# A change to a kernel

A Trainium2 kernel in Tile for eight cores. Each change is traced through the code before it is run; then its result is given, and at the end why.

## The inputs

From the reference program:

~~~python
D_MODEL = 1024
BATCH = 1
SEQ = 256
DEPTH = 1
MLSTM_HEADS = 4
MLSTM_HEAD_DIM = 256
MLSTM_WIDTH = MLSTM_HEADS * MLSTM_HEAD_DIM
MLSTM_CONV = 4
MLSTM_CHUNK = 64
MOBA_HEADS = 8
MOBA_HEAD_DIM = 128
MOBA_WIDTH = MOBA_HEADS * MOBA_HEAD_DIM
MOBA_BLOCK = 256
MOBA_TOPK = 3
MOBA_Q_CHUNK = 32
NUM_BUCKETS = 32
REL_MAX_DISTANCE = 128
D_FF = 2816
FFN_CONV = 3
ALPHA = (2 * DEPTH) ** 0.25
BETA = (8 * DEPTH) ** -0.25
LN_EPS = 1e-5
SPLIT_SIZES = (MLSTM_WIDTH, MLSTM_WIDTH, MLSTM_WIDTH, MLSTM_WIDTH,
               MLSTM_HEADS, MLSTM_HEADS,
               MOBA_WIDTH, MOBA_WIDTH, MOBA_WIDTH,
               D_MODEL, D_MODEL)
N_IN = 4 * MLSTM_WIDTH + 2 * MLSTM_HEADS + 3 * MOBA_WIDTH + 2 * D_MODEL
MLSTM_V_START = 2 * MLSTM_WIDTH
MLSTM_F_START = 4 * MLSTM_WIDTH + MLSTM_HEADS
MOBA_V_START = 4 * MLSTM_WIDTH + 2 * MLSTM_HEADS + 2 * MOBA_WIDTH
kernel_name = "hybrid_mlstm_moba_convffn_deepnorm"
~~~

The reference program's inputs, by name, type and shape, before any split over the cores:

~~~text
x: bfloat16 [1, 256, 1024]
w_in: bfloat16 [1, 1024, 9224]
b_in: bfloat16 [1, 9224]
conv_qk: bfloat16 [1, 4, 2048]
mlstm_norm: bfloat16 [1, 1024]
rel_bias: bfloat16 [32, 8]
w_branch_a: bfloat16 [1, 1024, 1024]
w_branch_b: bfloat16 [1, 1024, 1024]
w_out: bfloat16 [1, 1024, 1024]
ln1_g: bfloat16 [1, 1024]
ln1_b: bfloat16 [1, 1024]
w_up: bfloat16 [1, 1024, 5632]
conv_ffn: bfloat16 [1, 3, 5632]
w_down: bfloat16 [1, 2816, 1024]
ln2_g: bfloat16 [1, 1024]
ln2_b: bfloat16 [1, 1024]
~~~

## The kernel

This version passes the check below.

~~~python
import math
import ml_dtypes
import numpy as np
import concourse.bass as bass
import concourse.tile as tile
from concourse import mybir
BF = mybir.dt.bfloat16
F32 = mybir.dt.float32
ALU = mybir.AluOpType
ACTF = mybir.ActivationFunctionType
AX = mybir.AxisListType
ET = mybir.EngineType
GROUPS = [list(range(8))]
ALPHA = 2.0 ** 0.25
EPS = 1e-5
NEG = -1.0e30
OFF_Q, OFF_K, OFF_V, OFF_O, OFF_IF = 0, 1024, 2048, 3072, 4096
OFF_QB, OFF_KB, OFF_VB, OFF_GA, OFF_GB = 4104, 5128, 6152, 7176, 8200
FT = [(0, 128), (128, 128), (256, 96)]
def input_shard_spec():
    all8 = ("core_a", "core_b", "hbm")
    return {
        "mlstm_norm": (None, ("core_a", "core_b")),
        "rel_bias": (None, all8),
        "w_branch_a": (None, None, all8),
        "w_branch_b": (None, None, all8),
        "w_out": (None, None, all8),
        "w_down": (None, all8, None),
    }
def _onehot():
    n = np.arange(256, dtype=np.float32)
    nf = np.maximum(n, 16).astype(np.float32)
    large = 16 + (np.log(nf / np.float32(16)) / np.float32(math.log(8.0)) * np.float32(16)).astype(np.int32)
    large = np.minimum(large, 31)
    bucket = np.where(n < 16, n.astype(np.int32), large)
    t = np.zeros((33, 384), dtype=np.float32)
    for j in range(384):
        if j <= 255:
            t[bucket[255 - j], j] = 1.0
        else:
            t[32, j] = NEG
    return t.astype(ml_dtypes.bfloat16)
def kernel(tc: tile.TileContext, ins: dict, outs: list) -> None:
    nc = tc.nc
    V, S, G, PE, SP = nc.vector, nc.scalar, nc.gpsimd, nc.tensor, nc.sync
    x = ins["x"].rearrange("b s d -> (b s) d")
    w_in = ins["w_in"].rearrange("b d n -> (b d) n")
    b_in = ins["b_in"]
    out = outs[0].rearrange("b s d -> (b s) d")
    onehot_d = nc.inline_tensor(_onehot(), name="t5_onehot")
    with (
        tc.sbuf_pool(name="sb", bufs=1) as sb,
        tc.psum_pool(name="ps", bufs=7) as pp,
        tc.psum_pool(name="pd_", bufs=1) as dp,
        tc.manual_schedule(engines={ET.PE, ET.SP, ET.Activation, ET.DVE}),
    ):
        def st(shape, dt, name):
            return sb.tile(shape, dt, name=name)
        def bank(dt=F32):
            return pp.tile([128, 512 if dt == F32 else 1024], dt, name="bank", tag="bank")
        x_sb = st([128, 2, 1024], BF, "x_sb")
        for kk in range(2):
            S.dma_start(out=x_sb[:, :, kk * 512:(kk + 1) * 512], in_=x.rearrange("(t p) d -> p t d", p=128)[:, :, kk * 512:(kk + 1) * 512])
        w3 = w_in.rearrange("(k p) n -> p k n", p=128)
        S.preload_act_table_set("natural_log_exp_and_others")
        bif = st([128, 8], BF, "bif")
        S.dma_start(out=bif[:], in_=b_in[:, OFF_IF:OFF_IF + 8].partition_broadcast(128))
        wz = st([128, 512], BF, "wz")
        V.memset(wz[:], 0.0)
        pid_v = V.partition_id()
        head_v, half_v = pid_v // 2, pid_v % 2
        pid_s = SP.partition_id()
        head_s = pid_s // 2
        def wload(name, off, n):
            t = st([128, 8, n], BF, name)
            SP.dma_start(out=t[:], in_=w3[:, :, bass.ds(off, n)])
            return t
        def after(dma, prev):
            tc.add_manual_dep(dma.ins, prev.ins.name, mybir.DependencyInfo(mybir.DependencyClass.Sync, mybir.DependencyReason.DATA), reason="load behind exchange")
        wk = st([128, 8, 256], BF, "wk")
        for k0 in (0, 4):
            SP.dma_start(out=wk[:, k0:k0 + 4], in_=w3[:, k0:k0 + 4, bass.ds(head_s * 256 + OFF_K, 256)])
        cqo = st([8, 256], BF, "cqo")
        SP.dma_start(out=cqo[:], in_=ins["conv_qk"].rearrange("b t (a c) -> (b t a) c", c=1024)[:, bass.ds(head_s * 256, 256)])
        brow1 = st([128, 4, 256], BF, "brow1")
        V.memset(brow1[:], 0.0)
        SP.dma_start(out=brow1[0:1], in_=b_in[:, 0:4096].rearrange("b (a c) -> b a c", c=1024)[:, :, bass.ds(head_s * 256, 256)])
        w_if = st([128, 8, 8], BF, "w_if")
        SP.dma_start(out=w_if[:], in_=w3[:, :, OFF_IF:OFF_IF + 8])
        wq = wload("wq", head_s * 256 + OFF_Q, 256)
        brow2 = st([128, 5, 128], BF, "brow2")
        V.memset(brow2[:], 0.0)
        SP.dma_start(out=brow2[0:1], in_=b_in[:, 4104:9224].rearrange("b (a c) -> b a c", c=1024)[:, :, bass.ds(pid_s * 128, 128)])
        wkb = wload("wkb", pid_s * 128 + OFF_KB, 128)
        wo = wload("wo", head_s * 256 + OFF_O, 256)
        wv = wload("wv", head_s * 256 + OFF_V, 256)
        wqb = wload("wqb", pid_s * 128 + OFF_QB, 128)
        dum = dp.tile([128, 512], F32, name="dum")
        def warm(n, cols=256):
            for _ in range(n):
                PE.matmul(dum[:, 0:cols], lhsT=wz[:, 0:128], rhs=wz[:, 0:cols], start=True, stop=True)
        ident = st([128, 128], BF, "ident")
        G.memset(ident[:], 1.0)
        G.affine_select(ident[:], ident[:], [[-1, 128]], ALU.is_equal, 0.0, base=0, channel_multiplier=1)
        rb33 = st([33, 1], BF, "rb33")
        V.memset(rb33[:], 1.0)
        G.dma_start(out=rb33[0:32, :], in_=ins["rel_bias"][:, :])
        onehot = st([33, 384], BF, "onehot")
        G.dma_start(out=onehot[:], in_=onehot_d[:, :])
        xT = st([128, 8, 259], BF, "xT")
        V.memset(xT[:, :, 0:3], 0.0)
        kpre = st([128, 2, 259], BF, "kpre")
        V.memset(kpre[:, :, 0:3], 0.0)
        ones_b = st([128, 128], BF, "ones_b")
        V.memset(ones_b[:], 1.0)
        half_b = st([128, 1], BF, "half_b")
        V.memset(half_b[:], 0.5)
        ones_f = st([128, 128], F32, "ones_f")
        V.memset(ones_f[:], 1.0)
        warm(5, 512)
        zeros = st([128, 256], BF, "zeros")
        V.memset(zeros[:], 0.0)
        neghalf = st([128, 2], F32, "neghalf")
        V.memset(neghalf[:], -0.5)
        onesp = st([128, 259], BF, "onesp")
        V.memset(onesp[:], 1.0)
        V.memset(onesp[:, 0:3], 0.0)
        vm = st([128, 2, 257], BF, "vm")
        V.memset(vm[:, :, 256:257], 1.0)
        ub = st([128, 2, 3, 258], BF, "ub")
        V.memset(ub[:, :, :, 0:2], 0.0)
        cu = st([128, 2, 352], BF, "cu")
        V.memset(cu[:], 0.0)
        mrw = st([128, 256], BF, "mrw")
        V.memset(mrw[:], 0.0)
        ident_f = st([128, 128], F32, "ident_f")
        V.tensor_copy(ident_f[:], ident[:])
        pid_g = G.partition_id()
        tri_f = st([128, 128], F32, "tri_f")
        G.affine_select(tri_f[:], ones_f[:], [[1, 128]], ALU.is_ge, 0.0, base=0, channel_multiplier=-1)
        maskt = st([128, 384], BF, "maskt")
        G.affine_select(maskt[:], wz[:, 0:384], [[1, 384]], ALU.is_ge, NEG, base=-128, channel_multiplier=-1)
        cf_r = st([3, 2, 352], BF, "cf_r")
        G.dma_start(out=cf_r[:], in_=ins["conv_ffn"].rearrange("b t (a f) -> (b t) a f", a=2)[:, :, bass.ds(pid_g * 352, 352)])
        ln1_r = st([16, 128], BF, "ln1_r")
        G.dma_start(out=ln1_r[0:8, :], in_=ins["ln1_g"].rearrange("b (n p) -> (b n) p", p=128))
        G.dma_start(out=ln1_r[8:16, :], in_=ins["ln1_b"].rearrange("b (n p) -> (b n) p", p=128))
        anti = st([128, 128], BF, "anti")
        G.affine_select(anti[:], ones_b[:], [[1, 128]], ALU.is_equal, 0.0, base=-127, channel_multiplier=1)
        gain = st([128, 256], BF, "gain")
        G.dma_start(out=gain[:], in_=ins["mlstm_norm"][:, :].partition_broadcast(128))
        for kk in range(2):
            for t in range(2):
                p = bank(BF)
                for k in range(4):
                    PE.transpose(p[:, k * 128:(k + 1) * 128], x_sb[:, t, (kk * 4 + k) * 128:(kk * 4 + k + 1) * 128], ident[:])
                eng = S.copy if kk == 0 and t == 1 else V.tensor_copy
                eng(xT[:, kk * 4:kk * 4 + 4, 3 + t * 128:3 + (t + 1) * 128], p[:, 0:512].rearrange("p (k t) -> p k t", k=4))
        kT = st([128, 2, 256], BF, "kT")
        qpre = st([128, 2, 131], BF, "qpre")
        qT = st([128, 2, 128], BF, "qT")
        tk = st([128, 2, 256], F32, "tk")
        tq = st([128, 2, 128], F32, "tq")
        cvp = {}
        kps = [bank(), bank()]
        def kproj(ct, k0, k1):
            p = kps[ct]
            for k in range(k0, k1):
                PE.matmul(p[:, 0:256], lhsT=wk[:, k, ct * 128:(ct + 1) * 128], rhs=xT[:, k, 3:259], start=(k == 0), stop=(k == 7))
        def kconv(ct):
            p2 = bank()
            for j in range(4):
                PE.matmul(p2[:, 0:256], lhsT=dg[:, 1, ct, j], rhs=kpre[:, ct, j:j + 256], start=(j == 0), stop=(j == 3))
            S.activation(tk[:, ct], p2[:, 0:256], ACTF.Tanh, scale=0.5)
            cvp[1, ct] = p2
        def kfin(ct):
            V.scalar_tensor_tensor(kT[:, ct], tk[:, ct], 1.0, cvp[1, ct][:, 0:256], ALU.add, ALU.mult)
        def qproj(ct):
            p = bank()
            for k in range(8):
                PE.matmul(p[:, 0:131], lhsT=wq[:, k, ct * 128:(ct + 1) * 128], rhs=xo[:, k, :], start=(k == 0), stop=(k == 7))
            V.scalar_tensor_tensor(qpre[:, ct], oneso[:], qbias[:, ct:ct + 1], p[:, 0:131], ALU.mult, ALU.add)
        def qconv(ct):
            p2 = bank()
            for j in range(4):
                PE.matmul(p2[:, 0:128], lhsT=dg[:, 0, ct, j], rhs=qpre[:, ct, j:j + 128], start=(j == 0), stop=(j == 3))
            S.activation(tq[:, ct], p2[:, 0:128], ACTF.Tanh, scale=0.5)
            cvp[0, ct] = p2
        def qfin(ct):
            V.scalar_tensor_tensor(qT[:, ct], tq[:, ct], 1.0, cvp[0, ct][:, 0:128], ALU.add, ALU.mult)
        xo = st([128, 8, 131], BF, "xo")
        fp = bank()
        def fproj(i):
            for k in range(8):
                PE.matmul(fp[:, i * 8:(i + 1) * 8], lhsT=xT[:, k, 3 + i * 128:3 + (i + 1) * 128], rhs=w_if[:, k, :], start=(k == 0), stop=(k == 7))
        V.tensor_copy(xo[:], xT[:, :, bass.ds(half_v * 128, 131)])
        kproj(0, 0, 4)
        kproj(1, 0, 4)
        tb = bank(BF)
        for ct in range(2):
            PE.transpose(tb[:, ct * 8:ct * 8 + 8], cqo[:, ct * 128:(ct + 1) * 128], ident[0:8, 0:8])
        bo = bank()
        for c in range(2):
            PE.matmul(bo[:, c:c + 1], lhsT=brow1[:, 1, c * 128:(c + 1) * 128], rhs=ones_b[:, 0:1], start=True, stop=True)
            PE.matmul(bo[:, 2 + c:3 + c], lhsT=brow1[:, 0, c * 128:(c + 1) * 128], rhs=ones_b[:, 0:1], start=True, stop=True)
        kproj(0, 4, 8)
        fproj(0)
        fproj(1)
        kproj(1, 4, 8)
        taps = st([128, 2, 4, 2], F32, "taps")
        V.tensor_copy(taps[:].rearrange("p c t a -> p (c t a)"), tb[:, 0:16])
        own = st([128, 8], F32, "own")
        V.tensor_copy(own[:, 0:2], bo[:, 0:2])
        qbias = st([128, 2], F32, "qbias")
        V.tensor_copy(qbias[:], bo[:, 2:4])
        S.activation(kpre[:, 0, 3:259], kps[0][:, 0:256], ACTF.Identity, bias=own[:, 0:1])
        S.activation(kpre[:, 1, 3:259], kps[1][:, 0:256], ACTF.Identity, bias=own[:, 1:2])
        dg = st([128, 2, 2, 4, 128], BF, "dg")
        def dgb(a, ct, eng):
            for j in range(4):
                eng.tensor_scalar(dg[:, a, ct, j], ident[:], taps[:, ct, j, a:a + 1], None, ALU.mult)
        dgb(0, 1, G)
        dgb(1, 0, V)
        fi = st([128, 2, 8], F32, "fi")
        for i in range(2):
            V.tensor_tensor(fi[:, i], fp[:, i * 8:(i + 1) * 8], bif[:], ALU.add)
        fo = st([128, 2, 2], F32, "fo")
        V.tensor_copy(fo[:, :, 1:2], fi[:, :, bass.ds(head_v + 4, 1)])
        ab = st([128, 2], F32, "ab")
        V.scalar_tensor_tensor(ab[:], fo[:, :, 1], -1.0, fo[:, :, 1], ALU.mult, ALU.max)
        S.activation(ab[:], ab[:], ACTF.Exp, scale=-1.0)
        S.activation(ab[:], ab[:], ACTF.Ln, bias=1.0)
        V.tensor_copy(fo[:, :, 0:1], fi[:, :, bass.ds(head_v, 1)])
        oneso = st([128, 131], BF, "oneso")
        V.tensor_copy(oneso[:], onesp[:, bass.ds(half_v * 128, 131)])
        dgb(0, 0, V)
        lf = st([128, 2], F32, "lf")
        V.scalar_tensor_tensor(lf[:], fo[:, :, 1], 0.0, ab[:], ALU.min, ALU.subtract)
        tc.keep_in_program_order(S.preload_act_table_set("exp_and_others"))
        rp = bank()
        PE.matmul(rp[0:1, 0:384], lhsT=rb33[:], rhs=onehot[:], start=True, stop=True)
        rr = st([1, 384], BF, "rr")
        dgb(1, 1, V)
        kconv(0)
        bo2 = bank()
        for c, row in enumerate((brow2[:, 1, :], brow2[:, 0, :], brow2[:, 3, :], brow2[:, 4, :], brow2[:, 2, :])):
            PE.matmul(bo2[:, c:c + 1], lhsT=row, rhs=half_b[:] if c in (2, 3) else ones_b[:, 0:1], start=True, stop=True)
        V.tensor_copy(own[:, 2:7], bo2[:, 0:5])
        qs = st([128, 1], F32, "qs")
        V.tensor_scalar(qs[:], own[:, 3:4], -(128.0 ** -0.5), None, ALU.mult)
        qproj(0)
        bp = bank()
        PE.matmul(bp[:, 0:2], lhsT=tri_f[:], rhs=lf[:], start=True, stop=False)
        PE.matmul(bp[:, 1:2], lhsT=ones_f[:], rhs=lf[:, 0:1], start=False, stop=True)
        bcol = st([128, 2], F32, "bcol")
        V.tensor_copy(bcol[:], bp[:, 0:2])
        acol = st([128, 2], F32, "acol")
        V.tensor_tensor(acol[:], fo[:, :, 0], bcol[:], ALU.subtract)
        adg = st([128, 2, 128], F32, "adg")
        for i in range(2):
            V.tensor_scalar(adg[:, i], ident_f[:], acol[:, i:i + 1], None, ALU.mult)
        qproj(1)
        kconv(1)
        arow = bank()
        for i in range(2):
            PE.matmul(arow[:, i * 128:(i + 1) * 128], lhsT=ones_f[:], rhs=adg[:, i], start=True, stop=True)
        S.mul(rr[:], rp[0:1, 0:384], -1.0)
        kfin(0)
        mrow = st([128, 256], F32, "mrow")
        V.tensor_tensor_scan(mrow[:], arow[:, 0:256], zeros[:], 0.0, ALU.max, ALU.max)
        qconv(0)
        wvb = wload("wvb", pid_s * 128 + OFF_VB, 128)
        wga = wload("wga", pid_s * 128 + OFF_GA, 128)
        hank = st([128, 256], BF, "hank")
        rap = rr[:]
        SP.dma_start(out=hank[:], in_=bass.AP(tensor=rap.tensor, offset=rap.offset, ap=[list(rap.ap[0]), [1, 128], [1, 256]]))
        wgb = wload("wgb", pid_s * 128 + OFF_GB, 128)
        w_a = st([128, 4, 2, 128], BF, "w_a")
        SP.dma_start(out=w_a[:], in_=ins["w_branch_a"].rearrange("b (h p j) d -> p (b h) j d", p=128, j=2))
        w_b = st([128, 8, 128], BF, "w_b")
        SP.dma_start(out=w_b[:], in_=ins["w_branch_b"].rearrange("b (p k) d -> p (b k) d", p=128))
        w_up = st([128, 8, 2, 352], BF, "w_up")
        wu3 = ins["w_up"].rearrange("b (k p) f -> p (b k) f", p=128)
        SP.dma_start(out=w_up[:, :, 0, :], in_=wu3[:, :, bass.ds(pid_s * 352, 352)])
        mo = st([128, 128], F32, "mo")
        V.tensor_copy(mo[:], mrow[:, bass.ds(half_v * 128, 128)])
        nbo = st([128, 1], F32, "nbo")
        V.tensor_scalar(nbo[:], bcol[:, bass.ds(half_v, 1)], -1.0, None, ALU.mult)
        qfin(0)
        msk = st([128, 2, 128], F32, "msk")
        kb = st([128, 256], BF, "kb")
        qb = st([128, 256], BF, "qb")
        p = bank()
        for k in range(8):
            PE.matmul(p[:, 0:256], lhsT=wkb[:, k, :], rhs=xT[:, k, 3:259], start=(k == 0), stop=(k == 7))
        qconv(1)
        for i in range(2):
            V.tensor_tensor(msk[:, 1 - i], maskt[:, bass.ds(half_v * 128 + (1 - i) * 128, 128)], mo[:], ALU.subtract)
        kfin(1)
        qfin(1)
        S.activation(kb[:], p[:, 0:256], ACTF.Identity, bias=own[:, 2:3])
        mp = bank()
        PE.matmul(mp[:, 0:1], lhsT=mo[:], rhs=ident_f[:, 0:1], start=True, stop=True)
        dfl = st([128, 1], F32, "dfl")
        dd = st([128, 2, 128], F32, "dd")
        for i in range(2):
            S.activation(dd[:, i], msk[:, 1 - i], ACTF.Exp, bias=acol[:, i:i + 1])
        S.activation(dfl[:], mp[:, 0:1], ACTF.Exp, bias=nbo[:], scale=-1.0)
        po = bank()
        for k in range(8):
            PE.matmul(po[:, 0:256], lhsT=xo[:, k, 3:131], rhs=wo[:, k, :], start=(k == 0), stop=False)
        PE.matmul(po[:, 0:256], lhsT=ones_b[:], rhs=brow1[:, 3, :], start=False, stop=True)
        og = st([128, 256], F32, "og")
        S.activation(og[:], po[:, 0:256], ACTF.Tanh, scale=0.5)
        g4 = st([128, 128], F32, "g4")
        G.memset(g4[:], 1.0 / 8)
        g4v = g4[:].rearrange("p (a b) -> p a b", b=8)
        G.affine_select(g4v, g4v, [[-8, 16], [0, 8]], ALU.is_ge, 0.0, base=0, channel_multiplier=1)
        G.affine_select(g4v, g4v, [[8, 16], [0, 8]], ALU.is_ge, 0.0, base=7, channel_multiplier=-1)
        adi = st([128, 2, 128], BF, "adi")
        a_hi = float(np.float32(ml_dtypes.bfloat16(2 * ALPHA)))
        G.tensor_scalar(adi[:, 0], ident[:], a_hi, None, ALU.mult)
        G.tensor_scalar(adi[:, 1], ident[:], 2 * ALPHA - a_hi, None, ALU.mult)
        pT = st([128, 2, 128], BF, "pT")
        for i in range(2):
            p = bank()
            for ct in range(2):
                PE.matmul(p[:, 0:128], lhsT=kT[:, ct, i * 128:(i + 1) * 128], rhs=qT[:, ct], start=(ct == 0), stop=(ct == 1))
            V.scalar_tensor_tensor(pT[:, i], p[:, 0:128], 1.0 / 64.0, dd[:, i], ALU.mult, ALU.mult)
        V.scalar_tensor_tensor(og[:], og[:], 1.0, gain[:], ALU.add, ALU.mult)
        tc2 = bank(BF)
        PE.transpose(tc2[:, 0:16], ln1_r[:], ident[0:16, 0:16])
        for a in range(2):
            for i, (f0, fn) in enumerate(FT):
                c0 = 16 + (a * 3 + i) * 4
                PE.transpose(tc2[0:fn, c0:c0 + 3], cf_r[:, a, f0:f0 + fn], ident[0:3, 0:3])
        cfc = st([128, 24], F32, "cfc")
        for a in range(2):
            for i, (f0, fn) in enumerate(FT):
                c0 = (a * 3 + i) * 4
                V.tensor_copy(cfc[0:fn, c0:c0 + 3], tc2[0:fn, 16 + c0:16 + c0 + 3])
        gbc = st([128, 8, 2], BF, "gbc")
        V.tensor_copy(gbc[:, :, 0], tc2[:, 0:8])
        V.tensor_copy(gbc[:, :, 1], tc2[:, 8:16])
        V.tensor_copy(own[:, 7:8], gbc[:, bass.ds(pid_v, 1), 0])
        xown = st([128, 256], BF, "xown")
        V.tensor_copy(xown[:], xT[:, bass.ds(pid_v, 1), 3:259].rearrange("p a t -> p (a t)"))
        gh = st([128, 1], F32, "gh")
        V.tensor_scalar(gh[:], own[:, 7:8], 0.5, None, ALU.mult)
        for i in range(2):
            p = bank()
            for k in range(8):
                PE.matmul(p[:, 0:256], lhsT=xT[:, k, 3 + i * 128:3 + (i + 1) * 128], rhs=wv[:, k, :], start=(k == 0), stop=False)
            PE.matmul(p[:, 0:256], lhsT=ones_b[:], rhs=brow1[:, 2, :], start=False, stop=True)
            S.copy(vm[:, i, 0:256], p[:, 0:256])
        pq_ = bank()
        pn = bank()
        for k in range(8):
            if k == 4:
                for i in range(2):
                    PE.matmul(pn[:, 0:257], lhsT=pT[:, i], rhs=vm[:, i, :], start=(i == 0), stop=(i == 1))
            PE.matmul(pq_[:, 0:256], lhsT=wqb[:, k, :], rhs=xT[:, k, 3:259], start=(k == 0), stop=(k == 7))
        dn = st([128, 4], F32, "dn")
        bst = st([128, 6], F32, "bst")
        V.tensor_scalar(dn[:, 0:1], pn[:, 256:257], -1.0, dfl[:], ALU.mult, ALU.max)
        V.bn_stats(bst[:], pn[:, 0:256])
        mv = st([128, 2], F32, "mv")
        V.tensor_tensor(dn[:, 0:1], dn[:, 0:1], pn[:, 256:257], ALU.max)
        V.bn_aggr(mv[:], bst[:])
        V.tensor_tensor(dn[:, 1:2], dn[:, 0:1], dn[:, 0:1], ALU.mult)
        V.scalar_tensor_tensor(dn[:, 2:3], dn[:, 1:2], EPS, mv[:, 1:2], ALU.mult, ALU.add)
        G.tensor_tensor(dn[:, 3:4], dn[:, 2:3], neghalf[:, 0:1], ALU.pow)
        yc = st([128, 256], F32, "yc")
        V.scalar_tensor_tensor(yc[:], pn[:, 0:256], mv[:, 0:1], og[:], ALU.subtract, ALU.mult)
        S.activation(qb[:], pq_[:, 0:256], ACTF.Identity, bias=qs[:], scale=-(128.0 ** -0.5))
        pe_ = st([128, 384], BF, "pe_")
        dsm = st([128, 2, 128], BF, "dsm")
        sm = st([128, 2, 3], F32, "sm")
        pt = st([128, 384], BF, "pt")
        vb = st([128, 2, 128], BF, "vb")
        def vbp(i):
            p = bank()
            for k in range(8):
                PE.matmul(p[:, 0:128], lhsT=xT[:, k, 3 + i * 128:3 + (i + 1) * 128], rhs=wvb[:, k, :], start=(k == 0), stop=(k == 7))
            return p
        def msoft(i):
            n = 128 * (i + 1)
            o0 = 128 * i
            sc = bank()
            PE.matmul(sc[:, 0:n], lhsT=qb[:, i * 128:(i + 1) * 128], rhs=kb[:, 0:n], start=True, stop=False)
            PE.matmul(sc[:, 0:n], lhsT=anti[:], rhs=hank[:, 256 - n:256], start=False, stop=True)
            return sc
        def msoft1(i, sc):
            n = 128 * (i + 1)
            o0 = 128 * i
            V.tensor_reduce(sm[:, i, 0:1], sc[:, 0:n], AX.X, ALU.min)
            S.activation(pe_[:, o0:o0 + n], sc[:, 0:n], ACTF.Exp, bias=sm[:, i, 0:1], scale=-1.0, accum_out=sm[:, i, 1:2])
        def msoft2(i):
            V.reciprocal(sm[:, i, 2:3], sm[:, i, 1:2])
            V.tensor_scalar(dsm[:, i], ident[:], sm[:, i, 2:3], None, ALU.mult)
        tg = st([128, 2, 256], F32, "tg")
        tgb = {}
        def tgate(a, w, k0, k1):
            if k0 == 0:
                tgb[a] = bank()
            for k in range(k0, k1):
                PE.matmul(tgb[a][:, 0:256], lhsT=w[:, k, :], rhs=xT[:, k, 3:259], start=(k == 0), stop=(k == 7))
            if k1 == 8:
                S.activation(tg[:, a], tgb[a][:, 0:256], ACTF.Tanh, scale=0.5, bias=own[:, 4 + a:5 + a])
        vp0 = vbp(0)
        S.copy(vb[:, 0], vp0[:, 0:128])
        sc0 = msoft(0)
        sc1 = msoft(1)
        vp1 = vbp(1)
        msoft1(0, sc0)
        msoft1(1, sc1)
        ya = st([128, 256], BF, "ya")
        V.tensor_scalar(ya[:], yc[:], dn[:, 3:4], 0.5, ALU.mult, ALU.mult)
        S.copy(vb[:, 1], vp1[:, 0:128])
        msoft2(0)
        msoft2(1)
        yt = bank(BF)
        yav = ya[:].rearrange("t (p j) -> t j p", j=2)
        tgate(0, wga, 0, 2)
        for j in range(2):
            PE.transpose(yt[:, j * 128:(j + 1) * 128], yav[:, j, :], ident[:])
        tgate(0, wga, 2, 4)
        tp = [bank(), bank()]
        PE.matmul(tp[0][:, 0:128], lhsT=pe_[:, 0:128], rhs=dsm[:, 0], start=True, stop=True)
        S.copy(pt[:, 0:128], tp[0][:, 0:128])
        tgate(0, wga, 4, 5)
        for j in range(2):
            PE.matmul(tp[1][:, j * 128:128 + j * 128], lhsT=pe_[:, 128 + j * 128:256 + j * 128], rhs=dsm[:, 1], start=True, stop=True)
        ysa = st([128, 256], BF, "ysa")
        ysa_i = V.tensor_copy(ysa[:], yt[:, 0:256])
        V.tensor_copy(pt[:, 128:384], tp[1][:, 0:256])
        tgate(0, wga, 5, 8)
        tgate(1, wgb, 0, 1)
        yb = bank()
        PE.matmul(yb[:, 0:128], lhsT=vb[:, 0], rhs=pt[:, 0:128], start=True, stop=True)
        PE.matmul(yb[:, 128:256], lhsT=vb[:, 0], rhs=pt[:, 128:256], start=True, stop=False)
        PE.matmul(yb[:, 128:256], lhsT=vb[:, 1], rhs=pt[:, 256:384], start=False, stop=True)
        ysb = st([128, 256], BF, "ysb")
        ysb_i = S.activation(ysb[:], yb[:, 0:256], ACTF.Identity, bias=own[:, 6:7])
        tc.keep_in_program_order(S.preload_act_table_set("silu_and_others"))
        tgate(1, wgb, 1, 8)
        w_dn = st([128, 3, 1024], BF, "w_dn")
        wd2 = ins["w_down"].rearrange("b f d -> (b f) d")
        def wup_load(a, k0, k1, prev):
            after(SP.dma_start(out=w_up[:, k0:k1, a, :], in_=wu3[:, k0:k1, bass.ds(pid_s * 352 + a * 2816, 352)]), prev)
        w_o = st([128, 8, 128], BF, "w_o")
        after(SP.dma_start(out=w_o[:], in_=ins["w_out"].rearrange("b (p k) d -> p (b k) d", p=128)), ysb_i)
        wup_load(1, 0, 4, ysb_i)
        dgf = st([128, 2, 3, 3, 128], BF, "dgf")
        def dgf_build(i, a, eng):
            f0, fn = FT[i]
            for j in range(3):
                c0 = (a * 3 + i) * 4 + j
                if eng is S:
                    S.activation(dgf[0:fn, a, i, j], ident[0:fn, :], ACTF.Copy, scale=cfc[0:fn, c0:c0 + 1])
                else:
                    V.tensor_scalar(dgf[0:fn, a, i, j], ident[0:fn, :], cfc[0:fn, c0:c0 + 1], None, ALU.mult)
        ra_ = st([128, 8, 256], BF, "ra_")
        rb_ = st([128, 8, 256], BF, "rb_")
        rm = st([128, 8, 256], BF, "rm")
        rz = st([128, 8, 256], BF, "rz")
        rs = st([128, 8, 4], F32, "rs")
        r4 = [st([128, 8, 128], BF, f"r4_{t}") for t in range(2)]
        rx = [st([128, 128], BF, f"rx_{t}") for t in range(2)]
        r5 = [st([128, 1024], BF, "r5_0")]
        r6 = [st([64, 1024], BF, f"r6_{h}") for h in range(2)]
        with tc.collective(
            replica_groups=GROUPS,
            shared_outs=[ra_[:], rb_[:], rm[:], rz[:], rs[:], r4[0][:], r4[1][:], rx[0][:], rx[1][:], r5[0][:], r6[0][:], r6[1][:]],
            sems=14,
        ) as cc:
            sems = list(cc.sems)
            def gather(dst, src, pat="R p f -> S p R f", **kw):
                sem = sems.pop()
                inc = cc.remote_dma_broadcast_einops(dst, src, remote_sem=sem, repeat=pat, **kw)
                cc.wait_inc(sem, inc, acquire=[dst])
            def spread(dst, src):
                gather(dst, src, pat="R (a k) f -> S (R a) k f", sizes={"k": 8})
            gather(ra_[:], ysa[:])
            spread(rb_[:], ysb[:])
            cs = {}
            def colsum(a, k0=0, k1=8):
                if k0 == 0:
                    cs[a] = bank()
                p = cs[a]
                for k in range(k0, k1):
                    PE.matmul(p[0:2, 0:352], lhsT=gbc[:, k, :], rhs=w_up[:, k, a, :], start=(k == 0), stop=(k == 7))
                if k1 == 8:
                    S.copy(cu[0:2, a], p[0:2, 0:352])
            colsum(0, 0, 3)
            m1 = st([128, 256], F32, "m1")
            m2 = st([128, 256], F32, "m2")
            mg = st([128, 256], BF, "mg")
            pa = bank()
            for t in range(2):
                for k in range(8):
                    h, j = k // 2, k % 2
                    PE.matmul(pa[:, t * 128:(t + 1) * 128], lhsT=w_a[:, h, j, :], rhs=ra_[:, 2 * h + t, j * 128:(j + 1) * 128], start=(k == 0), stop=(k == 7))
            V.scalar_tensor_tensor(m1[:], tg[:, 0], 1.0, pa[:, 0:256], ALU.add, ALU.mult)
            pb = [bank(), bank()]
            for t in range(2):
                c = slice(t * 128, (t + 1) * 128)
                for k in range(8):
                    PE.matmul(pb[t][:, 0:128], lhsT=w_b[:, k, :], rhs=rb_[:, k, c], start=(k == 0), stop=(k == 7))
                V.scalar_tensor_tensor(m2[:, c], tg[:, 1, c], 1.0, pb[t][:, 0:128], ALU.add, ALU.mult)
                mg_i = V.tensor_tensor(mg[:, c], m1[:, c], m2[:, c], ALU.add)
                spread(rm[:, :, c], mg[:, c])
            wup_load(1, 4, 8, mg_i)
            for i in range(2):
                dgf_build(i, 0, V)
                dgf_build(i, 1, S)
            colsum(0, 3, 8)
            zb = st([128, 256], BF, "zb")
            zg = st([128, 256], BF, "zg")
            zq = st([128, 256], BF, "zq")
            pst = bank()
            pz = [bank(), bank()]
            for t in range(2):
                for e in range(2):
                    PE.matmul(pz[t][:, 0:128], lhsT=adi[:, e], rhs=xown[:, t * 128:(t + 1) * 128], start=(e == 0), stop=False)
            for t in range(2):
                c = slice(t * 128, (t + 1) * 128)
                for k in range(8):
                    PE.matmul(pz[t][:, 0:128], lhsT=w_o[:, k, :], rhs=rm[:, k, c], start=False, stop=(k == 7))
                zg_i = V.tensor_scalar(zg[:, c], pz[t][:, 0:128], gh[:], None, ALU.mult)
                gather(rz[:, :, c], zg[:, c])
                S.activation(zq[:, c], pz[t][:, 0:128], ACTF.Square, scale=0.5)
                S.mul(zb[:, c], pz[t][:, 0:128], 0.5)
            colsum(1, 0, 4)
            for t in range(2):
                c = slice(t * 128, (t + 1) * 128)
                for a, src in ((1, zq), (0, zb)):
                    PE.matmul(pst[:, a * 2 + t:a * 2 + t + 1], lhsT=src[:, c], rhs=ones_b[:, 0:1], start=True, stop=True)
            colsum(1, 4, 8)
            sst = st([128, 4], F32, "sst")
            V.tensor_copy(sst[:], pst[:, 0:4])
            gather(rs[:], sst[:])
            dgf_build(2, 0, S)
            dgf_build(2, 1, V)
            tot = st([128, 4], F32, "tot")
            tot_i = V.reduce_sum(tot[:], rs[:].rearrange("p r f -> p f r"), AX.X)
            mu = st([128, 2, 2], F32, "mu")
            mub = st([128, 2, 2], BF, "mub")
            mr = st([128, 2], F32, "mr")
            ve = st([128, 2], F32, "ve")
            msq = st([128, 2], F32, "msq")
            rstd = st([128, 2], F32, "rstd")
            V.tensor_scalar(mu[:, :, 0], tot[:, 0:2], -1.0 / 1024, None, ALU.mult)
            V.tensor_scalar(ve[:], tot[:, 2:4], 1.0 / 1024, EPS, ALU.mult, ALU.add)
            V.tensor_tensor(msq[:], mu[:, :, 0], mu[:, :, 0], ALU.mult)
            V.tensor_tensor(ve[:], ve[:], msq[:], ALU.subtract)
            G.tensor_tensor(rstd[:], ve[:], neghalf[:], ALU.pow)
            V.tensor_tensor(mu[:, :, 1], ve[:], rstd[:], ALU.mult)
            V.tensor_copy(mub[:], mu[:])
            rdg = st([128, 2, 2, 128], BF, "rdg")
            for i in range(2):
                V.tensor_scalar(rdg[:, i, 0], ident[:], rstd[:, i:i + 1], None, ALU.mult)
                V.scalar_tensor_tensor(rdg[:, i, 1], ident[:], rstd[:, i:i + 1], rdg[:, i, 0], ALU.mult, ALU.subtract)
            rsa = st([128, 2], F32, "rsa")
            V.tensor_scalar(rsa[:], rstd[:], ALPHA, None, ALU.mult)
            V.tensor_tensor(mr[:], mu[:, :, 0], rsa[:], ALU.mult)
            after(SP.dma_start(out=w_dn[:, 0:2, :], in_=wd2[0:256, :].rearrange("(k p) d -> p k d", p=128)), tot_i)
            SP.dma_start(out=w_dn[0:96, 2, :], in_=wd2[256:352, :])
            g1row = st([128, 128], BF, "g1row")
            SP.dma_start(out=g1row[:], in_=ins["ln1_g"][:, bass.ds(pid_s * 128, 128)].partition_broadcast(128))
            b1row = st([128, 128], BF, "b1row")
            SP.dma_start(out=b1row[:], in_=ins["ln1_b"][:, bass.ds(pid_s * 128, 128)].partition_broadcast(128))
            b1a = st([128, 128], F32, "b1a")
            G.tensor_scalar(b1a[:], b1row[:], ALPHA, None, ALU.mult)
            g2 = st([128, 128], BF, "g2")
            b2 = st([128, 128], BF, "b2")
            for t, nm in ((g2, "ln2_g"), (b2, "ln2_b")):
                a = ins[nm].rearrange("b (q f) -> (b q) f", f=128)
                src = bass.AP(tensor=a.tensor, offset=a.offset, ap=[[0, 16], [128, 8], [1, 128]])
                SP.dma_start(out=t[:], in_=src)
            hT = st([128, 3, 256], BF, "hT")
            ups = {}
            cvs = {}
            def up(i, a, c0=0, c1=256):
                f0, fn = FT[i]
                if c0 == 0:
                    ups[i, a] = bank()
                for k in range(8):
                    PE.matmul(ups[i, a][0:fn, c0:c1], lhsT=w_up[:, k, a, f0:f0 + fn], rhs=rz[:, k, c0:c1], start=(k == 0 and c0 == 0), stop=False)
            def corr(i, a):
                f0, fn = FT[i]
                PE.matmul(ups[i, a][0:fn, 0:256], lhsT=cu[:, a, f0:f0 + fn], rhs=mrw[:], start=False, stop=True)
            def evict(i, a):
                f0, fn = FT[i]
                V.tensor_tensor(ub[0:fn, a, i, 2:258], ups[i, a][0:fn, 0:256], rrow[0:fn, :], ALU.mult)
            def conv(i, a):
                f0, fn = FT[i]
                p2 = bank()
                for j in range(3):
                    PE.matmul(p2[0:fn, 0:256], lhsT=dgf[0:fn, a, i, j, 0:fn], rhs=ub[0:fn, a, i, j:j + 256], start=(j == 0), stop=(j == 2))
                cvs[i, a] = p2
            ucs = [st([128, 256], F32, f"uc{i}") for i in range(2)]
            def vconv(i, a):
                c0 = (a * 3 + i) * 4
                uc = ucs[i]
                S.activation(uc[:], ub[:, a, i, 0:256], ACTF.Copy, scale=cfc[:, c0:c0 + 1])
                for j in (1, 2):
                    V.scalar_tensor_tensor(uc[:], ub[:, a, i, j:j + 256], cfc[:, c0 + j:c0 + j + 1], uc[:], ALU.mult, ALU.add)
                cvs[i, a] = uc
            th = [st([128, 256], F32, f"th{i}") for i in range(3)]
            def silu(i, c0=0, c1=256):
                f0, fn = FT[i]
                S.activation(th[i][0:fn, c0:c1], cvs[i, 0][0:fn, c0:c1], ACTF.Silu)
            def gate(i, c0=0, c1=256):
                f0, fn = FT[i]
                V.tensor_tensor(hT[0:fn, i, c0:c1], th[i][0:fn, c0:c1], cvs[i, 1][0:fn, c0:c1], ALU.mult)
            pdn = {}
            def down(t, n, i):
                f0, fn = FT[i]
                if i == 0:
                    pdn[t, n] = bank()
                PE.matmul(pdn[t, n][:], lhsT=hT[0:fn, i, t * 128:(t + 1) * 128], rhs=w_dn[0:fn, i, n * 512:(n + 1) * 512], start=(i == 0), stop=(i == 1))
            up(0, 0, 0, 128)
            up(1, 0, 0, 128)
            up(0, 0, 128, 256)
            up(1, 0, 128, 256)
            up(0, 1)
            up(1, 1)
            prr2 = bank()
            for i in range(2):
                PE.matmul(prr2[0:2, i * 128:(i + 1) * 128], lhsT=mub[:, i, :], rhs=ident[:], start=True, stop=True)
            prr = bank()
            for i in range(2):
                for e in range(2):
                    PE.matmul(prr[:, i * 128:(i + 1) * 128], lhsT=ones_b[:], rhs=rdg[:, i, e], start=(e == 0), stop=(e == 1))
            rrow = st([128, 256], F32, "rrow")
            V.tensor_copy(rrow[:], prr[:, 0:256])
            S.copy(mrw[0:2, :], prr2[0:2, 0:256])
            up(2, 0, 0, 128)
            corr(0, 0)
            corr(0, 1)
            corr(1, 0)
            corr(1, 1)
            evict(0, 0)
            evict(0, 1)
            up(2, 0, 128, 256)
            up(2, 1)
            evict(1, 0)
            evict(1, 1)
            corr(2, 0)
            corr(2, 1)
            conv(0, 0)
            vconv(0, 1)
            silu(0)
            evict(2, 0)
            conv(1, 0)
            evict(2, 1)
            gate(0)
            zt = bank(BF)
            for i in range(2):
                PE.transpose(zt[:, i * 128:(i + 1) * 128], zb[:, i * 128:(i + 1) * 128], ident[:])
            vconv(1, 1)
            silu(1)
            conv(2, 0)
            silu(2)
            conv(2, 1)
            gate(2)
            gate(1, 0, 128)
            gate(1, 128, 256)
            x1 = st([128, 2, 128], F32, "x1")
            x1b = st([128, 2, 128], BF, "x1b")
            for i in range(2):
                S.activation(x1[:, i], zt[:, i * 128:(i + 1) * 128], ACTF.Identity, bias=mr[:, i:i + 1], scale=rsa[:, i:i + 1])
                G.tensor_tensor(x1[:, i], x1[:, i], g1row[:], ALU.mult)
                G.tensor_tensor(x1b[:, i], x1[:, i], b1a[:], ALU.add)
            for t in range(2):
                sem = sems.pop()
                inc = cc.remote_dma_broadcast_einops(rx[t][:], x1b[:, t], remote_sem=sem, rearrange="R (S p) f -> S (p R) f")
                cc.wait_inc(sem, inc, acquire=[rx[t][:]])
            pd = [st([128, 1024], BF, f"pd{t}") for t in range(2)]
            for t, i in ((0, 0), (1, 0), (0, 2), (0, 1), (1, 2), (1, 1)):
                for n in range(2):
                    down(t, n, i)
                if i != 1:
                    continue
                V.tensor_copy(pd[t][:, 0:512], pdn[t, 0][:])
                S.copy(pd[t][:, 512:1024], pdn[t, 1][:])
                sem = sems.pop()
                inc = cc.remote_dma_broadcast_einops(
                    r4[t][:], pd[t][:].rearrange("p (q f) -> p q f", q=8), remote_sem=sem, rearrange="R (S p) j f -> S (p j) R f"
                )
                cc.wait_inc(sem, inc, acquire=[r4[t][:]])
            warm(7)
            bs2 = [st([128, 6], F32, f"bs2_{t}") for t in range(2)]
            mv2 = [st([128, 2], F32, f"mv2_{t}") for t in range(2)]
            st2 = st([128, 2, 3], F32, "st2")
            fc = st([128, 2, 128], F32, "fc")
            fo2 = [st([128, 128], BF, f"fo2_{t}") for t in range(2)]
            pf = [bank(), bank()]
            pq = [bank(), bank()]
            def ln2_sum(t):
                for r in range(8):
                    PE.matmul(pf[t][:, 0:128], lhsT=ident[:], rhs=r4[t][:, r, :], start=False, stop=(r == 7))
                V.bn_stats(bs2[t][:], pf[t][:, 0:128])
            def ln2_aggr(t, fn=None, *a):
                V.bn_aggr(mv2[t][:], bs2[t][:])
                if fn:
                    fn(*a)
                V.scalar_tensor_tensor(mv2[t][:, 1:2], mv2[t][:, 0:1], mv2[t][:, 0:1], mv2[t][:, 1:2], ALU.mult, ALU.add)
            def ln2_var0(t):
                q = pq[t]
                PE.matmul(q[:, 0:2], lhsT=g4[:], rhs=mv2[t][:], start=True, stop=True)
                V.tensor_scalar(st2[:, t, 0:1], q[:, 1:2], EPS, None, ALU.add)
            def ln2_var1(t):
                q = pq[t]
                V.scalar_tensor_tensor(st2[:, t, 1:2], q[:, 0:1], q[:, 0:1], st2[:, t, 0:1], ALU.mult, ALU.subtract, reverse1=True)
                G.tensor_tensor(st2[:, t, 2:3], st2[:, t, 1:2], neghalf[:, 0:1], ALU.pow)
            def ln2_fc(t):
                V.scalar_tensor_tensor(fc[:, t], pf[t][:, 0:128], pq[t][:, 0:1], g2[:], ALU.subtract, ALU.mult)
            def ln2_out(t):
                V.scalar_tensor_tensor(fo2[t][:], fc[:, t], st2[:, t, 2:3], b2[:], ALU.mult, ALU.add)
                if t == 0:
                    gather(r5[0][:], fo2[0][:], pat="R (p j) f -> S (R p) (j f)", sizes={"j": 8})
                else:
                    for h in range(2):
                        gather(r6[h][:], fo2[1][h * 64:(h + 1) * 64, :], pat="R (p j) f -> S (R p) (j f)", sizes={"j": 8})
            for t in range(2):
                PE.matmul(pf[t][:, 0:128], lhsT=ident[:], rhs=rx[t][:], start=True, stop=False)
            ln2_sum(0)
            ln2_aggr(0)
            ln2_sum(1)
            ln2_var0(0)
            ln2_aggr(1, ln2_var1, 0)
            ln2_fc(0)
            ln2_var0(1)
            ln2_var1(1)
            ln2_out(0)
            ln2_fc(1)
            ln2_out(1)
        SP.dma_start(out=out[0:128, :], in_=r5[0][:])
        out4 = out[128:256, :].rearrange("(r h p) f -> h r p f", h=2, p=8)
        for h in range(2):
            SP.dma_start(out=out4[h], in_=r6[h][:])
~~~

## The check

Each version is built for the chip and then run in the instruction-level simulator with its race detector on. The run must end, and the outputs must be finite and agree with the reference within bounds. A version can fail by a data race, a semaphore race, a deadlock, NaN or inf, wrong values, a read of memory that it has not written, or a refusal by the build. The simulator fills memory that was never written with NaN and refuses most reads of bytes that still belong to an earlier tile. Tile gives a tile its slot at its first write; tiles of one tag take their slots in the order in which the code first writes them, while other ready work may be reordered; a deadlock over slots is found when the kernel is built.

## Change 1, to the kernel above

~~~diff
--- before.py
+++ after.py
@@ -449,8 +449,8 @@
         def wup_load(a, k0, k1, prev):
             after(SP.dma_start(out=w_up[:, k0:k1, a, :], in_=wu3[:, k0:k1, bass.ds(pid_s * 352 + a * 2816, 352)]), prev)
         w_o = st([128, 8, 128], BF, "w_o")
+        wup_load(1, 0, 4, ysb_i)
         after(SP.dma_start(out=w_o[:], in_=ins["w_out"].rearrange("b (p k) d -> p (b k) d", p=128)), ysb_i)
-        wup_load(1, 0, 4, ysb_i)
         dgf = st([128, 2, 3, 3, 128], BF, "dgf")
         def dgf_build(i, a, eng):
             f0, fn = FT[i]
@@ -483,16 +483,20 @@
                 gather(dst, src, pat="R (a k) f -> S (R a) k f", sizes={"k": 8})
             gather(ra_[:], ysa[:])
             spread(rb_[:], ysb[:])
-            cs = {}
-            def colsum(a, k0=0, k1=8):
-                if k0 == 0:
-                    cs[a] = bank()
-                p = cs[a]
+            csb = bank()
+            cuc = st([128, 12], BF, "cuc")
+            ctr = [bank(BF), bank(BF)]
+            def colsum(a, k0, k1):
                 for k in range(k0, k1):
-                    PE.matmul(p[0:2, 0:352], lhsT=gbc[:, k, :], rhs=w_up[:, k, a, :], start=(k == 0), stop=(k == 7))
-                if k1 == 8:
-                    S.copy(cu[0:2, a], p[0:2, 0:352])
-            colsum(0, 0, 3)
+                    for i, (f0, fn) in enumerate(FT):
+                        c0 = (a * 3 + i) * 2
+                        PE.matmul(csb[0:fn, c0:c0 + 2], lhsT=w_up[:, k, a, f0:f0 + fn], rhs=gbc[:, k, :], start=(a == 0 and k == 0 and i == 0), stop=(a == 1 and k == 7 and i == 2))
+            def coltr(a):
+                for i, (f0, fn) in enumerate(FT):
+                    c0 = (a * 3 + i) * 2
+                    PE.transpose(ctr[a][0:2, f0:f0 + fn], cuc[0:fn, c0:c0 + 2], ident[0:fn, 0:fn])
+                S.copy(cu[0:2, a], ctr[a][0:2, 0:352])
+            colsum(0, 0, 8)
             m1 = st([128, 256], F32, "m1")
             m2 = st([128, 256], F32, "m2")
             mg = st([128, 256], BF, "mg")
@@ -514,7 +518,8 @@
             for i in range(2):
                 dgf_build(i, 0, V)
                 dgf_build(i, 1, S)
-            colsum(0, 3, 8)
+            colsum(1, 0, 4)
+            warm(4)
             zb = st([128, 256], BF, "zb")
             zg = st([128, 256], BF, "zg")
             zq = st([128, 256], BF, "zq")
@@ -531,12 +536,14 @@
                 gather(rz[:, :, c], zg[:, c])
                 S.activation(zq[:, c], pz[t][:, 0:128], ACTF.Square, scale=0.5)
                 S.mul(zb[:, c], pz[t][:, 0:128], 0.5)
-            colsum(1, 0, 4)
             for t in range(2):
                 c = slice(t * 128, (t + 1) * 128)
                 for a, src in ((1, zq), (0, zb)):
                     PE.matmul(pst[:, a * 2 + t:a * 2 + t + 1], lhsT=src[:, c], rhs=ones_b[:, 0:1], start=True, stop=True)
-            colsum(1, 4, 8)
+            zt = bank(BF)
+            for i in range(2):
+                PE.transpose(zt[:, i * 128:(i + 1) * 128], zb[:, i * 128:(i + 1) * 128], ident[:])
+            warm(2)
             sst = st([128, 4], F32, "sst")
             V.tensor_copy(sst[:], pst[:, 0:4])
             gather(rs[:], sst[:])
@@ -624,7 +631,11 @@
             up(1, 0, 0, 128)
             up(0, 0, 128, 256)
             up(1, 0, 128, 256)
+            colsum(1, 4, 8)
+            V.tensor_copy(cuc[:], csb[:, 0:12])
             up(0, 1)
+            coltr(0)
+            coltr(1)
             up(1, 1)
             prr2 = bank()
             for i in range(2):
@@ -656,9 +667,6 @@
             conv(1, 0)
             evict(2, 1)
             gate(0)
-            zt = bank(BF)
-            for i in range(2):
-                PE.transpose(zt[:, i * 128:(i + 1) * 128], zb[:, i * 128:(i + 1) * 128], ident[:])
             vconv(1, 1)
             silu(1)
             conv(2, 0)
@@ -673,6 +681,7 @@
                 S.activation(x1[:, i], zt[:, i * 128:(i + 1) * 128], ACTF.Identity, bias=mr[:, i:i + 1], scale=rsa[:, i:i + 1])
                 G.tensor_tensor(x1[:, i], x1[:, i], g1row[:], ALU.mult)
                 G.tensor_tensor(x1b[:, i], x1[:, i], b1a[:], ALU.add)
+            tc.keep_in_program_order(S.preload_act_table_set("natural_log_exp_and_others"))
             for t in range(2):
                 sem = sems.pop()
                 inc = cc.remote_dma_broadcast_einops(rx[t][:], x1b[:, t], remote_sem=sem, rearrange="R (S p) f -> S (p R) f")
@@ -714,7 +723,8 @@
             def ln2_var1(t):
                 q = pq[t]
                 V.scalar_tensor_tensor(st2[:, t, 1:2], q[:, 0:1], q[:, 0:1], st2[:, t, 0:1], ALU.mult, ALU.subtract, reverse1=True)
-                G.tensor_tensor(st2[:, t, 2:3], st2[:, t, 1:2], neghalf[:, 0:1], ALU.pow)
+                S.activation(st2[:, t, 2:3], st2[:, t, 1:2], ACTF.Ln)
+                S.activation(st2[:, t, 2:3], st2[:, t, 2:3], ACTF.Exp, scale=-0.5)
             def ln2_fc(t):
                 V.scalar_tensor_tensor(fc[:, t], pf[t][:, 0:128], pq[t][:, 0:1], g2[:], ALU.subtract, ALU.mult)
             def ln2_out(t):
@@ -732,9 +742,9 @@
             ln2_var0(0)
             ln2_aggr(1, ln2_var1, 0)
             ln2_fc(0)
+            ln2_out(0)
             ln2_var0(1)
             ln2_var1(1)
-            ln2_out(0)
             ln2_fc(1)
             ln2_out(1)
         SP.dma_start(out=out[0:128, :], in_=r5[0][:])
~~~

### Trace

1. The hunks, in order.
   - Load order on SP: `wup_load(1, 0, 4, ysb_i)` now precedes the `w_o` load; both still follow `ysb_i`.
   - `colsum` is rewritten. New tiles are `csb` (tag bank, F32), `cuc` [128, 12] BF and `ctr` (two BF banks). Output is now [fn, 2] per FT tile, with columns `c0 = (a * 3 + i) * 2`, 0 to 11. `coltr` transposes back into `cu`.
   - `colsum(0, 0, 8)` runs before `pa`. `colsum(1, 0, 4)` and `warm(4)` replace `colsum(0, 3, 8)`.
   - The two old `colsum(1, ...)` calls go. `zt` is made right after `pst`, followed by `warm(2)`.
   - After four `up` calls come `colsum(1, 4, 8)` and `V.tensor_copy(cuc[:], csb[:, 0:12])`; `coltr(0)` and `coltr(1)` follow `up(0, 1)`.
   - The old `zt` place is removed.
   - A table preload is added before the `rx` sends.
   - `ln2_var1` uses Ln and Exp on ScalarE instead of `pow` on GpSimd.
   - `ln2_out(0)` moves before `ln2_var0(1)`.

2. Load order. `colsum(1, 0, 4)` reads `w_up[:, 0:4, 1]`, written by the load tied to `ysb_i`. `colsum(1, 4, 8)` reads k 4 to 7, written by `wup_load(1, 4, 8, mg_i)`. `mg_i` depends on `pa`, `pb` and the gates, all issued earlier on PE than any instruction that needs this load. `w_o` is read at `pz`, and its load waits for nothing later. No cycle arises.

3. Accumulation flags in `csb`. Is one `start` enough for six column groups? The first matmul, a=0 k=0 i=0, has fn=128, so it covers all four quadrants and clears the bank's bits. The Trainium skill's PSUM page says that a matmul without the flag overwrites where the bit is clear and adds where it is set.
   - First trips: a=0 k=0 i=1 lands on columns 2:4, clear, and overwrites. i=2 lands on partitions 0:96, columns 4:6, and overwrites.
   - Middle trip: k=4 adds onto all three.
   - a=1 k=0 starts columns 6:8, 8:10 and 10:12 with clear bits and overwrites.
   - Last trip: a=1 k=7 i=2 adds on 0:96 of columns 10:12 and stops.

   No other start-flag matmul enters this bank meanwhile: `warm` writes `dum`, and `pa`, `pb`, `pz`, `pst`, `zt` and `ups` have tiles of their own. The sums come out right on the rows that are written.

4. Operands of the new matmuls. The stationary operand is `w_up[:, k, a, f0:f0 + fn]`, [128, fn], the moving one `gbc[:, k, :]`, [128, 2], the output [fn, 2] at partition 0. The shapes agree. `coltr` transposes `cuc[0:fn, c0:c0 + 2]` (BF) with `ident[0:fn, 0:fn]` into BF PSUM [2, fn]; the runs 128, 128 and 96 are even and start on 4-byte boundaries. `S.copy(cu[0:2, a], ctr[a][0:2, 0:352])` reads 0:128, 128:256 and 256:352, all written.

5. Slots, 7 in tag bank. Does the long life of `csb` and `zt` leave PE waiting on itself?
   - At `pa` and `pb`: `csb` + 3 = 4, and V frees three of them.
   - At `pz`, `pst`, `zt`: `csb`, two `pz`, `pst`, `zt` = 5. `pz` and `pst` are read by S and V without later PE work.
   - First `up` calls: `csb`, `zt`, `ups[0,0]`, `ups[1,0]` = 4. The cuc copy then ends `csb`.
   - `up(0, 1)`: `zt` + 3 = 4; `ctr` makes 6, and both are freed by S copies.
   - `up(1, 1)`: 5; `prr2` and `prr` make 7. `V.tensor_copy(rrow...)` and `S.copy(mrw...)` free both, needing only earlier PE work.
   - `up(2, 0)`: 6. `evict(0, 0)` and `evict(0, 1)` need `corr(0, *)`, which PE issues next with no new bank.
   - `up(2, 1)` then makes 5 or fewer after those evictions, and the convs are freed by S and V.
   - `zt` ends at the `x1` activations, before the `pd` copies on S. The four `pdn` banks need only that and the gates.

   No slot deadlock is found.

6. Who writes every byte of `csb[:, 0:12]`? The copy reads 128 partitions by 12 columns. FT is `[(0, 128), (128, 128), (256, 96)]`, so for i=2 the matmul writes `csb[0:96, 4:6]` and `csb[0:96, 10:12]`. Partitions 96 to 127 of columns 4, 5, 10 and 11 belong to the fourth quadrant and to no output of this tile. Might the opening `start` cover them? Its output is [0:128, 0:2]; over the rest of the bank it clears bits only. The PSUM page states that unwritten bytes in the zero region keep their old data.

7. What stands in those bytes? All seven slots have been used by earlier tiles well before `csb`, whose slot is given at its first write. There is no memset of `csb`, and the only writer under that name is `colsum`. So `V.tensor_copy(cuc[:], csb[:, 0:12])` reads 32 partitions × 4 columns that hold an earlier tile's data, or NaN if nobody ever wrote them. That the later `coltr` uses only `cuc[0:96]` for i=2 spares the values, but the read itself has occurred. The printed kernel elsewhere bounds such reads, as in `V.tensor_copy(cfc[0:fn, c0:c0 + 3], tc2[0:fn, ...])`.

8. `cu` and `corr`. `corr(0, 0)` comes after both `coltr` calls in code, and the copy to `cu` orders it. Rows 2 and up stay zero from `V.memset(cu[:], 0.0)`. This place holds.

9. Moved `zt`. It reads `zb` for both t, written by `S.mul` just before; PE waits on S, and S waits on `pz` only. Its readers stay the `x1` activations. Nothing writes the tile in between.

10. Tail. `st2[:, t, 1:2]` is variance plus EPS, so Ln is finite, and Exp with scale -0.5 gives the power. Both functions are in `natural_log_exp_and_others`, preloaded after the last Silu; the `pd` copy is filler available in every set. `ln2_out(0)` needs `st2[:, 0, 2:3]` from S, and S waits only on earlier V work. The semaphore pops number 1+1+2+2+1+2+2+1+2 = 14, equal to `sems=14`, and keep the order r5 before r6.

11. Weighing. The slots, table sets and semaphores close by steps 5 and 10. What remains is the whole-partition copy out of `csb`, which on every schedule touches 32 partitions of four columns that this tile never wrote. The forecast is a refused read in the simulator at that copy; a NaN finding would be the second reading of the same bytes.

Verdict before the run: it reads memory that it has not written, or goes out of bounds (chance of passing: 12 in 100).

### Result

The version read memory that it had not written, or went out of bounds.

~~~text
concourse.bass_interp.WorkerFailure: Worker process crashed during simulation: 3 (exit code 1), 5 (exit code 1), 7 (exit code 1), 8 (exit code 1)
Worker 3 raised RuntimeError: Attempt to read data for psum tensor bank_632 (id: 41) accessed memory that's potentially conflicting with
- bank_549 (line 60, id: 34)
(The other workers' errors are in this exception's `raised`, and on stderr.)
~~~

## Why change 1 failed

Another version passed the same check. Against the failing version:

~~~diff
--- before.py
+++ after.py
@@ -489,13 +489,16 @@
             def colsum(a, k0, k1):
                 for k in range(k0, k1):
                     for i, (f0, fn) in enumerate(FT):
-                        c0 = (a * 3 + i) * 2
-                        PE.matmul(csb[0:fn, c0:c0 + 2], lhsT=w_up[:, k, a, f0:f0 + fn], rhs=gbc[:, k, :], start=(a == 0 and k == 0 and i == 0), stop=(a == 1 and k == 7 and i == 2))
+                        c0 = i * 4 + a * 2
+                        PE.matmul(csb[0:fn, c0:c0 + 2], lhsT=w_up[:, k, a, f0:f0 + fn], rhs=gbc[:, k, :], start=False, stop=False)
             def coltr(a):
                 for i, (f0, fn) in enumerate(FT):
-                    c0 = (a * 3 + i) * 2
+                    c0 = i * 4 + a * 2
                     PE.transpose(ctr[a][0:2, f0:f0 + fn], cuc[0:fn, c0:c0 + 2], ident[0:fn, 0:fn])
                 S.copy(cu[0:2, a], ctr[a][0:2, 0:352])
+            def colzero(start):
+                PE.matmul(csb[:, 0:12], lhsT=wz[:, 0:128], rhs=wz[:, 0:12], start=start, stop=not start)
+            colzero(True)
             colsum(0, 0, 8)
             m1 = st([128, 256], F32, "m1")
             m2 = st([128, 256], F32, "m2")
@@ -632,6 +635,7 @@
             up(0, 0, 128, 256)
             up(1, 0, 128, 256)
             colsum(1, 4, 8)
+            colzero(False)
             V.tensor_copy(cuc[:], csb[:, 0:12])
             up(0, 1)
             coltr(0)
~~~

The message says that a `bank` tile was read where `bank_549` stood, and its line 60 is only the `bank` helper that makes every tile of the tag. The repair changes only how `csb` is written and laid out, and it passes, so the tile read is `csb`, whose only reader is `V.tensor_copy(cuc[:], csb[:, 0:12])`. That copy takes 128 partitions by 12 columns. The only writer under that name is `colsum`, whose output is `csb[0:fn, c0:c0 + 2]`; for the last entry of `FT`, `(256, 96)`, fn is 96. With `c0 = (a * 3 + i) * 2` this leaves partitions 96 to 127 of columns 4, 5, 10 and 11 unwritten. The `start` flag clears bits over the bank, not data (PSUM page), so those bytes still belong to the tile that held the slot before. The checker's rule, stated with the kernel, refuses such a read.

The repair's `colzero(True)` runs a zero matmul over `csb[:, 0:12]`, writing all 128 partitions and all 12 columns before the sums, which then add with `start=False`. That gives the bytes an owner and cures the read. `colzero(False)` adds zeros and closes the group; the new column order only regroups each tile's pairs.

A chip's result would not change: `coltr` reads `cuc[0:fn, ...]`, so the stale 32 partitions never reach `cu`. Only the checker objects.

The trace in hindsight. The forecast was right. Steps 6 and 7 decided it: fn = 96 against a copy of 128 partitions, 32 partitions by 4 columns left over, with no memset of `csb`. The message, an earlier bank tile's data, settles step 7's alternative between old data and NaN in favour of old data.

Step 5 gives one count only as a bound: "`up(2, 1)` then makes 5 or fewer after those evictions". The code issues `up(2, 1)` before `evict(1, 0)`, so with `zt`, `ups[1,0]`, `ups[1,1]`, `ups[2,0]` and `ups[2,1]` live it makes exactly 5, which the bound allows; the closing stands. The flag arithmetic of step 3 and the 14 pops of step 10 recount correctly.

To carry over. When a PSUM tile is filled by pieces of unequal partition count and then copied whole, check that every partition and column of the copy was written under that name; a `start` matmul clears bits over the bank, not data.
